# A change to a kernel

A Trainium2 kernel in Tile. Each change is traced through the code before it is run; then its result is given, and at the end why.

## The inputs

From the reference program:

~~~python
D_MODEL = 1024
BATCH = 1
SEQ = 512
DEPTH = 2
DEC_BATCH = 8
DEC_SEQ = 1
PAST_LEN = 4096
PAGE_SIZE = 128
N_META = 16
N_EVEN = (DEPTH + 1) // 2
N_ODD = DEPTH // 2
A_HEADS = 4
A_DK = 128
A_DV = 128
A_W = A_HEADS * A_DK
B_HEADS = 8
B_N = 64
B_W = B_HEADS * B_N
B_DECAY_LORA = 64
B_AAA_LORA = 64
B_GATE_LORA = 128
B_PROJ = 3 * B_W + B_DECAY_LORA + B_AAA_LORA + B_GATE_LORA
EVEN_PROJ = 4 * A_W + B_PROJ
EVEN_MIX = A_W + B_W
RWKV_GN_EPS = 64e-5
C_HEADS = 4
C_DK = 128
C_DV = 256
C_KW = C_HEADS * C_DK
C_VW = C_HEADS * C_DV
C_GATE_LORA = 16
C_GATE_TAU = 16.0
ODD_PROJ = 2 * C_KW + 2 * C_VW + C_GATE_LORA
D_FF = 2816
CHUNK = 32
RMS_EPS = 1e-6
kernel_name = 'hgrn2_rwkv7_gla_macaron_step'
~~~

The reference program's inputs, by name, type and shape:

~~~text
x_prompt: float32 [1, 512, 1024]
x_sample: float32 [8, 1, 1024]
state_hgrn: float32 [1, 8, 4, 128, 128]
state_rwkv: float32 [1, 8, 8, 64, 64]
state_rwkv_shift: float32 [1, 8, 1792]
state_gla: float32 [1, 8, 4, 128, 256]
meta_tokens: float32 [16, 1024]
norm_ffn1: float32 [2, 1024]
ffn1_gate: float32 [2, 1024, 2816]
ffn1_up: float32 [2, 1024, 2816]
ffn1_down: float32 [2, 2816, 1024]
norm_mix: float32 [2, 1024]
even_w_in: float32 [1, 1024, 3840]
hgrn_lb: float32 [1, 512]
hgrn_norm: float32 [1, 512]
rwkv_mu: float32 [1, 1792]
rwkv_w0: float32 [1, 512]
rwkv_w2: float32 [1, 64, 512]
rwkv_a0: float32 [1, 512]
rwkv_a2: float32 [1, 64, 512]
rwkv_g2: float32 [1, 128, 512]
rwkv_kk: float32 [1, 512]
rwkv_ka: float32 [1, 512]
rwkv_rk: float32 [1, 512]
rwkv_ln_w: float32 [1, 512]
rwkv_ln_b: float32 [1, 512]
even_w_out: float32 [1, 1024, 1024]
odd_w_in: float32 [1, 1024, 3088]
gla_gate_up: float32 [1, 16, 512]
gla_gate_b: float32 [1, 512]
gla_norm: float32 [1, 256]
odd_w_out: float32 [1, 1024, 1024]
norm_ffn2: float32 [2, 1024]
ffn2_gate: float32 [2, 1024, 2816]
ffn2_up: float32 [2, 1024, 2816]
ffn2_down: float32 [2, 2816, 1024]
final_norm: float32 [1024]
~~~

## The kernel

This version passes the check below. Parts that the changes do not touch are left out, as marked.

~~~python
import math
from contextlib import ExitStack, contextmanager
from itertools import chain
import numpy as np
import concourse.bass as bass
import concourse.tile as tile
from concourse import mybir
from concourse._compat import with_exitstack
F32 = mybir.dt.float32
F32R = mybir.dt.float32r
U8 = mybir.dt.uint8
AF = mybir.ActivationFunctionType
ALU = mybir.AluOpType
AX = mybir.AxisListType
T = 536
TP = 528
PARTS = [(0, 272), (272, 536)]
NM = 16
NB = 8
D = 1024
NK = 8
DFF = 2816
FT = 22
EPS = 1e-6
GN_EPS = 64e-5
DECAY_C = math.exp(-0.5)
CHUNKS = [(0, 16)] + [(16 + 64 * j, 64) for j in range(8)]
LEVELS = [1, 2, 4, 8, 16, 32, 64]
VECS = [
    ("norm_ffn1", 16), ("norm_mix", 16), ("norm_ffn2", 16), ("final_norm", 8),
    ("hgrn_lb", 4), ("hgrn_norm", 4), ("rwkv_mu", 14), ("rwkv_w0", 4), ("rwkv_a0", 4),
    ("rwkv_kk", 4), ("rwkv_ka", 4), ("rwkv_rk", 4), ("rwkv_ln_w", 4), ("rwkv_ln_b", 4),
    ("gla_gate_b", 4), ("gla_norm", 2),
]
VROW = {}
_r = 0
for _n, _c in VECS:
    VROW[_n] = _r
    _r += _c
NVEC = _r
NT = 6
NBD = 4
HRATE = 0.5
OSTEP = 5
ORATE = 0.45
WPRIO = 60
RS = 6
CF_ID, CF_ONE, CF_BONE, CF_MG, CF_II, CF_RM, CF_END = 0, 128, 256, 384, 896, 1152, 1688
CU_R, CU_G, CU_END = 0, 6 * 256, 6 * 256 + 8 * 128
def const_arrays():
    p = np.arange(128)
    h, t = p // 64, p % 64
    same = h[:, None] == h[None, :]
    row, col = t[:, None], t[None, :]
    eye = np.eye(128, dtype=np.float32)
    cf = np.zeros((128, CF_END), np.float32)
    cf[:, CF_ID:CF_ID + 128] = eye
    cf[:, CF_ONE:CF_ONE + 128] = 1.0
    cf[:, CF_BONE:CF_BONE + 128] = same
    up_strict = same & (row < col)
    up_incl = row <= np.arange(64)[None, :]
    cf[:, CF_MG:CF_MG + 512] = np.concatenate(
        [same & (col < row), up_strict, up_incl, up_strict, up_incl], axis=1)
    cf[:, CF_II:CF_II + 256] = np.concatenate([eye, eye], axis=1)
    rm = np.ones((T,), np.float32)
    for c0, _ in CHUNKS:
        rm[c0] = 0.0
    rm[TP:] = 0.0
    cf[:, CF_RM:CF_RM + T] = rm[None, :]
    cu = np.zeros((128, CU_END), np.float32)
    for i, b in enumerate(LEVELS[:6]):
        low = same & (row // (2 * b) == col // (2 * b)) & ((row // b) % 2 == 1) & ((col // b) % 2 == 0)
        cu[:, CU_R + 256 * i:CU_R + 256 * i + 256] = np.concatenate([low, low.T], axis=1)
    s, u = p[:, None], p[None, :]
    cu[:, CU_G:CU_G + 128] = s == u
    for i, b in enumerate(LEVELS):
        m = (s // (2 * b) == u // (2 * b)) & ((u // b) % 2 == 1) & ((s // b) % 2 == 0)
        cu[:, CU_G + 128 * (i + 1):CU_G + 128 * (i + 2)] = m
    return cf, cu
@with_exitstack
def trunk(ctx, tc, A, O):
    nc = tc.nc
    P = 128
    cnt = [0]
    def til(pool, shape, tag, dt=F32, bufs=None):
        cnt[0] += 1
        kw = {} if bufs is None else {"bufs": bufs}
        return pool.tile(shape, dt, tag=tag, name=f"{tag}_{cnt[0]}", **kw)
    cst = ctx.enter_context(tc.tile_pool(name="cst", bufs=1))
    act = ctx.enter_context(tc.tile_pool(name="act", bufs=1))
    wpool = ctx.enter_context(tc.tile_pool(name="wpool", bufs=3))
    dram = ctx.enter_context(tc.tile_pool(name="dram", bufs=2, space=bass.MemoryType.DRAM))
    rings = {}
    @contextmanager
    def psum(**sizes):
        with ExitStack() as es:
            for tag, n in sizes.items():
                rings[tag] = es.enter_context(tc.tile_pool(name=f"ps{tag}", bufs=n, space=bass.MemoryType.PSUM))
            yield
    def bank(tag="m"):
        return til(rings[tag], [P, 512], tag)
    cf = til(cst, [P, CF_END], "cf")
    cu = til(cst, [P, CU_END], "cu", U8)
    ident = cf[:, CF_ID:CF_ID + P]
    ones = cf[:, CF_ONE:CF_ONE + P]
    bones = cf[:, CF_BONE:CF_BONE + P]
    maskg = cf[:, CF_MG:CF_MG + 512]
    eye2 = cf[:, CF_II:CF_II + 256]
    rmask = cf[:, CF_RM:CF_RM + T]
    epst = til(cst, [P, 2], "epst")
    vcol = til(cst, [P, NVEC], "vcol")
    hh = til(act, [P, NK, T], "hh", F32R)
    hl = til(act, [P, NK, T], "hl", F32R)
    def vec(name, i):
        r = VROW[name] + i
        return vcol[:, r:r + 1]
    def wide(lhsT, rhs, fn, parts=PARTS, tag="m"):
        for a, b in parts:
            ps = bank(tag)
            nc.tensor.matmul(ps[:, :b - a], lhsT, rhs[:, a:b], start=True, stop=True)
            fn(ps[:, :b - a], slice(a, b))
    X = {}
    npool = ctx.enter_context(tc.tile_pool(name="npool", bufs=1))
    def sum_to_rstd(acc, scale, lhs, out):
        def fn(ps, sl):
            nc.scalar.activation(out[:, sl], ps, AF.Sqrt, bias=epst[:, 0:1], scale=scale)
            nc.vector.reciprocal(out[:, sl], out[:, sl])
        wide(lhs, acc, fn)
    def squares(tiles):
        acc = None
        for ap in tiles:
            if acc is None:
                acc = til(npool, [P, T], "acc")
                nc.scalar.activation(acc, ap, AF.Square)
            else:
                sq = til(npool, [P, T], "sq")
                nc.scalar.activation(sq, ap, AF.Square)
                nc.vector.tensor_add(acc, acc, sq)
        return acc
    def norm_split(name, l, sl=slice(0, T)):
        for k in range(NK):
            g = vec(name, 8 * l + k)
            x = X['x'][:, k, sl]
            nc.scalar.activation(hh[:, k, sl], x, AF.Copy, scale=g)
            nc.vector.scalar_tensor_tensor(hl[:, k, sl], x, g, hh[:, k, sl].bitcast(F32), ALU.mult, ALU.subtract)
    def late(make):
        made = []
        def get():
            if not made:
                made.append(make())
            return made[0]
        return get
    def norm_rstd():
        acc = squares([X['x'][:, k] for k in range(NK)])
        def make():
            rstd = til(npool, [P, T], "rstd", bufs=2)
            sum_to_rstd(acc, 1.0 / D, ones, rstd)
            return rstd
        return late(make)
    def norm_in(name, l):
        norm_split(name, l)
        return norm_rstd()
    def unit(w, r0, c0, nk, cuts=1):
        raw = til(wpool, [P, NK, P], "raw", bufs=2)
        hi = til(wpool, [P, NK, P], "whi", F32R, bufs=2)
        lo = til(wpool, [P, NK, P], "wlo", F32R, bufs=2)
        nc.sync.dma_start(raw[:, :nk], w[r0:r0 + nk * P, c0:c0 + P].rearrange("(k p) m -> p k m", p=P))
        with tc.high_priority(WPRIO):
            for i in range(cuts):
                ks = slice(nk * i // cuts, nk * (i + 1) // cuts)
                nc.scalar.copy(hi[:, ks], raw[:, ks])
                nc.vector.tensor_sub(lo[:, ks], raw[:, ks], hi[:, ks].bitcast(F32))
        return hi, lo
    def dense(u, nk, rh, rl, fn, parts=PARTS):
        hi, lo = u
        for a, b in parts:
            ps = bank("d")
            o = ps[:, :b - a]
            for k in range(nk):
                h, l = rh(k)[:, a:b], rl(k)[:, a:b]
                nc.tensor.matmul(o, hi[:, k], h, start=(k == 0), stop=False)
                nc.tensor.matmul(o, hi[:, k], l, start=False, stop=False)
                nc.tensor.matmul(o, lo[:, k], h, start=False, stop=(k == nk - 1))
            fn(o, slice(a, b))
    def proj(w, c0, fn, parts=PARTS, u=None):
        dense(u or unit(w, 0, c0, NK), NK, lambda k: hh[:, k], lambda k: hl[:, k], fn, parts)
    def pair(items, rstd):
        us = [u or unit(w, 0, c0, NK) for w, c0, _, u in items]
        outs = []
        for part in PARTS:
            for u, (_, _, fn, _) in zip(us, items):
                dense(u, NK, lambda k: hh[:, k], lambda k: hl[:, k],
                      lambda ps, sl, fn=fn: outs.append((fn, ps, sl)), [part])
                rstd()
        for fn, ps, sl in outs:
            fn(ps, sl)
    def scaled(out, rstd):
        return lambda ps, sl: nc.vector.tensor_mul(out[:, sl], ps, rstd()[:, sl])
    def ffn(l, pre, rstd, first=None, done=None, start=None):
        wg, wu, wd = A[f"{pre}_gate"][l], A[f"{pre}_up"][l], A[f"{pre}_down"][l]
        with tc.tile_pool(name="ffn", bufs=2) as fp:
            for k0, k1 in ((0, 8), (8, 16), (16, 22)):
                hid = []
                for j in range(k0, k1):
# ... lines 205 to 207 left out
                    if j == 0:
                        us = first or (None, None)
                        pair([(wg, 0, scaled(g, rstd), us[0]), (wu, 0, scaled(uu, rstd), us[1])], rstd)
                        nc.scalar.activation(s, g, AF.Silu)
                    else:
                        proj(wg, 128 * j, scaled(g, rstd))
                        nc.scalar.activation(s, g, AF.Silu)
# ... lines 215 to 220 left out
                    hid.append((fh, fl))
                    if j == 1 and start is not None:
                        start()
                nk = k1 - k0
                fin = done is not None and k1 == FT
                for parts in ([PARTS[:1], PARTS[1:]] if fin else [PARTS]):
                    for m in range(NK):
                        def add(ps, sl, xv=X['x'][:, m]):
                            nc.vector.scalar_tensor_tensor(xv[:, sl], ps, 0.5, xv[:, sl], ALU.mult, ALU.add)
                        dense(unit(wd, 128 * k0, 128 * m, nk, 2 if fin else 1), nk, lambda k: hid[k][0], lambda k: hid[k][1], add,
                              parts)
                        if fin:
                            done(m, parts[0])
    def mix_out(w, part):
        for m in range(NK):
            xv = X['x'][:, m]
            proj(w, 128 * m, lambda ps, sl: nc.vector.tensor_add(xv[:, sl], ps, xv[:, sl]), [part],
                 unit(w, 0, 128 * m, NK, 2))
            yield
    def gla_core(hp, q, k, f, vs, emit_o, s_out, hb):
        nv = len(vs)
        W = 128 * nv
# ... lines 243 to 260 left out
        scores(0)
        yield
        nc.vector.tensor_mul(q[:, 0:TP], q[:, 0:TP], f[:, 0:TP])
        dcur, off = f[:, 0:TP], 0
        for li, b in enumerate(LEVELS):
            scores(li + 1)
            lo = 0 if b <= 8 else NM
            n = (TP - lo) // (2 * b)
            dv2 = (dcur if b <= 8 else dcur[:, -2 * n:]).rearrange("p (n w) -> p n w", w=2)
            qv = q[:, lo:TP].rearrange("p (n w b) -> p n w b", w=2, b=b)
            kv = k[:, lo:TP].rearrange("p (n w b) -> p n w b", w=2, b=b)
# ... lines 272 to 277 left out
            dcur, off = nxt, off + n
            yield
        dch = dcur
        ktm = til(hp, [P, 4, P], "ktm", bufs=hb)
# ... lines 282 to 290 left out
            nc.scalar.copy(vt[:, :, 128 * i:128 * i + 128], pv2)
        mtm = til(hp, [NM, P + W], "mtm", bufs=hb)
        pm = bank()
        nc.tensor.transpose(pm[0:NM, 0:P], k[:, 0:NM], ident)
        for i in range(nv):
            nc.tensor.transpose(pm[0:NM, P + P * i:2 * P + P * i], vs[i][:, 0:NM], ident)
        nc.scalar.copy(mtm, pm[0:NM, :P + W])
        yield
        S = [None]
        s1 = til(hp, [P, W], "S", bufs=5 * hb)
        pk0 = bank()
        nc.tensor.matmul(pk0[:, :W], mtm[:, 0:P], mtm[:, P:P + W], start=True, stop=True)
        nc.scalar.copy(s1, pk0[:, :W])
        S.append(s1)
        for c in range(4):
            pkc = bank()
            nc.tensor.matmul(pkc[:, :W], ktm[:, c], vt[:, c], start=True, stop=True)
            s2 = til(hp, [P, W], "S", bufs=5 * hb)
            nc.vector.scalar_tensor_tensor(s2, S[-1], dch[:, c:c + 1], pkc[:, :W], ALU.mult, ALU.add)
            S.append(s2)
        nc.sync.dma_start(s_out, S[-1])
        yield
        for i in range(nv):
            vsl = slice(128 * i, 128 * i + 128)
            om = bank()
            nc.tensor.matmul(om[:, :NM], mtm[:, P + 128 * i:P + 128 * i + 128], accm, start=True, stop=True)
            emit_o(i, om[:, :NM], slice(0, NM))
            oc = bank()
            ov = oc.rearrange("p (c t) -> p c t", c=4)
            for c in range(4):
                nc.tensor.matmul(ov[:, c], vt[:, c, vsl], acc[:, c], start=True, stop=False)
                nc.tensor.matmul(ov[:, c], S[c + 1][:, vsl], q[:, NM + P * c:NM + P * c + P], start=False, stop=True)
            emit_o(i, oc, slice(NM, TP))
            yield
    def gla_step(hp, q, k, f, vs, emit_o, st_in, st_out, hb, nb):
        nv = len(vs)
        W = 128 * nv
        vtm = til(hp, [NB, W], "vsm", bufs=hb)
        pv = bank()
        for i in range(nv):
            nc.tensor.transpose(pv[0:NB, 128 * i:128 * i + 128], vs[i][:, TP:T], ident)
        nc.scalar.copy(vtm, pv[0:NB, :W])
        dv = til(dram, [NB, W], f"dv{nv}")
        nc.sync.dma_start(dv, vtm)
        dvf = dv.rearrange("b w -> (b w)")
        po = bank()
        for b0 in range(0, NB, nb):
            full = [P, nb, W]
            bs = slice(TP + b0, TP + b0 + nb)
            vb = til(hp, full, "vb", bufs=hb)
            nc.sync.dma_start(vb.rearrange("p b w -> p (b w)"), dvf[b0 * W:(b0 + nb) * W].partition_broadcast(P))
            st = til(hp, full, "st", bufs=hb)
            nc.sync.dma_start(st, st_in[b0:b0 + nb].rearrange("b k v -> k b v"))
            nc.gpsimd.tensor_mul(vb, vb, k[:, bs].unsqueeze(2).to_broadcast(full))
            nc.vector.tensor_mul(st, st, f[:, bs].unsqueeze(2).to_broadcast(full))
            nc.vector.tensor_add(st, st, vb)
            nc.sync.dma_start(st_out[b0:b0 + nb].rearrange("b k v -> k b v"), st)
            for b in range(nb):
                for i in range(nv):
                    c = NB * i + b0 + b
                    nc.tensor.matmul(po[:, c:c + 1], st[:, b, 128 * i:128 * i + 128],
                                     q[:, TP + b0 + b:TP + b0 + b + 1], start=True, stop=True)
            yield
        for i in range(nv):
            emit_o(i, po[:, NB * i:NB * i + NB], slice(TP, T))
    def even_mixer(rstd, xd, left):
        w_in = A["even_w_in"][0]
        c0 = 2048
        right = ExitStack()
        mx = right.enter_context(tc.tile_pool(name="mx", bufs=1, side="right"))
        g2 = til(mx, [P, 512], "g2")
        lg = til(mx, [P, T], "lg")
        shl = til(mx, [P, 14, 9], "shl")
        R = [dict(sl=til(mx, [P, 4, T], f"sl{p}"), r=til(mx, [P, T], f"r{p}"), wc=til(mx, [P, 9], f"wc{p}"),
                  ws=til(mx, [P, NB], f"ws{p}"))
             for p in range(4)]
        oa = [til(mx, [P, T], f"oa{h}") for h in range(4)]
        nc.scalar.dma_start(g2, A["rwkv_g2"][0])
        he = ExitStack()
        hp = he.enter_context(tc.tile_pool(name="hp", bufs=1))
        th = hgrn_thread(hp, rstd, w_in, oa)
        with psum(d=4, m=4):
            with tc.tile_pool(name="etmp", bufs=1, side="right") as tmp:
                rwkv_in(tmp, rstd, w_in, c0, g2, lg, shl, R, th)
        with psum(d=2, m=2, w=4):
            pb = right.enter_context(tc.tile_pool(name="pb", bufs=1, side="right"))
            ts = chain(*(rsample(R[p], p, lambda i: til(npool, [P, T], ("acc", "sq")[i])) for p in range(4)))
            tw = waves(pb, R)
            state = {"h": True}
            late = None
            credit = 0.0
            def late_steps():
                hgrn_norm(oa)
                yield
                for p in range(4):
                    yield from rpost(mx, p, R[p], g2, lg, 0)
            xp = None
            n = 0
            for w in tw:
                n += 1
                if n % RS == 0:
                    next(ts, None)
                if state["h"]:
                    credit += HRATE
                    while credit >= 1.0 and state["h"]:
                        credit -= 1.0
                        if next(th, None) is None:
                            state["h"] = False
                            he.close()
                            xp = left.enter_context(tc.tile_pool(name="xp1", bufs=1))
                            enter(xp, xd)
                elif w >= 6:
                    if late is None:
                        late = late_steps()
                    next(late, None)
            if state["h"]:
                for _ in th:
                    pass
                he.close()
                xp = left.enter_context(tc.tile_pool(name="xp1", bufs=1))
                enter(xp, xd)
            for _ in ts:
                pass
            if late is None:
                late = late_steps()
            for _ in late:
                pass
            for p in (0, 2):
                gens = [rpost(mx, i, R[i], g2, lg, 1) for i in (p, p + 1)]
                while gens:
                    gens = [g for g in gens if next(g, 0) is None]
            for part in PARTS:
                for _ in mix_out(A["even_w_out"][0], part):
                    pass
                norm_split("norm_ffn2", 0, slice(*part))
        right.close()
    def hgrn_norm(oa):
        acc = squares(oa)
        ro = til(npool, [P, T], "rstd", bufs=2)
        sum_to_rstd(acc, 1.0 / 512, ones, ro)
        for k in range(4):
            nc.vector.tensor_mul(oa[k], oa[k], ro)
            gcol = vec("hgrn_norm", k)
            nc.scalar.activation(hh[:, k], oa[k], AF.Copy, scale=gcol)
            nc.vector.scalar_tensor_tensor(hl[:, k], oa[k], gcol, hh[:, k].bitcast(F32), ALU.mult, ALU.subtract)
    def hgrn_thread(hp, rstd, w_in, oa):
        lb = til(hp, [P, 4], "lb")
        oml = til(hp, [P, 4], "oml")
        l4 = vcol[:, VROW["hgrn_lb"]:VROW["hgrn_lb"] + 4]
        pe = til(hp, [P, 4], "pe")
        nc.vector.tensor_sub(pe, l4, l4)
        nc.scalar.activation(pe, pe, AF.Exp)
        rs = til(hp, [P, 4], "rs")
        nc.vector.reciprocal(rs, pe)
        nc.vector.tensor_mul(pe, pe, rs)
        nc.vector.tensor_sub(lb, pe, pe)
        nc.vector.tensor_scalar(oml, lb, -1.0, 1.0, ALU.mult, ALU.add)
        for h in range(4):
            q = til(hp, [P, T], "hq")
            proj(w_in, 128 * h, lambda ps, sl: nc.vector.scalar_tensor_tensor(
                q[:, sl], ps, 128.0 ** -0.5, rstd()[:, sl], ALU.mult, ALU.mult))
            yield 1
            f = til(hp, [P, T], "hf")
            k = til(hp, [P, T], "hk")
            proj(w_in, 512 + 128 * h, scaled(f, rstd))
            nc.scalar.activation(k, f, AF.Sigmoid, scale=-1.0)
            nc.scalar.activation(f, f, AF.Sigmoid)
            nc.vector.tensor_scalar(f, f, oml[:, h:h + 1], lb[:, h:h + 1], ALU.mult, ALU.add)
            nc.scalar.activation(k, k, AF.Copy, scale=oml[:, h:h + 1])
            yield 1
            v = til(hp, [P, T], "hv")
            proj(w_in, 1024 + 128 * h, scaled(v, rstd))
            sv = til(hp, [P, T], "dlev", bufs=1)
            nc.scalar.activation(sv, v, AF.Sigmoid)
            nc.vector.tensor_mul(v, v, sv)
            yield 1
            ga = oa[h]
            proj(w_in, 1536 + 128 * h, scaled(ga, rstd))
            nc.scalar.activation(ga, ga, AF.Sigmoid)
            yield 1
            def emit_o(i, ps, sl):
                nc.vector.tensor_mul(oa[h][:, sl], ps, oa[h][:, sl])
            gens = [gla_step(hp, q, k, f, [v], emit_o, A["state_hgrn"][0, :, h], O["hgrn_sample"][0, :, h], 1, 4),
                    gla_core(hp, q, k, f, [v], emit_o, O["hgrn_prompt"][0, 0, h], 1)]
            while gens:
                gens = [g for g in gens if next(g, 0) is None]
                yield 1
    def rwkv_in(tmp, rstd, w_in, c0, g2, lg, shl, R, th):
        def tt():
            return til(tmp, [P, T], "t", bufs=NT)
        w2a2 = til(tmp, [P, 512], "w2a2")
        nc.scalar.dma_start(w2a2[0:64], A["rwkv_w2"][0])
        nc.scalar.dma_start(w2a2[64:128], A["rwkv_a2"][0])
        lw = til(tmp, [P, T], "lw")
        def shift_in():
            pb = til(tmp, [P, T + 1], "pb", bufs=2)
            nc.gpsimd.memset(pb[:, 0:1], 0.0)
            return pb
        def shifted(m, out, pb=None):
            if pb is None:
                pb = shift_in()
                proj(w_in, c0 + 128 * m, scaled(pb[:, 1:T + 1], rstd))
            nc.scalar.copy(shl[:, m], pb[:, TP:T + 1])
            df = tt()
            nc.gpsimd.tensor_sub(df[:, 0:TP], pb[:, 0:TP], pb[:, 1:TP + 1])
            nc.gpsimd.tensor_sub(df[:, TP:T], shp[:, m], pb[:, TP + 1:T + 1])
            nc.vector.scalar_tensor_tensor(out, df, vec("rwkv_mu", m), pb[:, 1:T + 1], ALU.mult, ALU.add)
        def rows_in(p):
            Q = R[p]
            shifted(p, Q["r"])
            shifted(4 + p, Q["sl"][:, 1])
            shifted(8 + p, Q["sl"][:, 2])
        def prep(p):
            Q = R[p]
            r, bt, k, v, at, wc = Q["r"], Q["sl"][:, 0], Q["sl"][:, 1], Q["sl"][:, 2], Q["sl"][:, 3], Q["wc"]
            ws = Q["ws"]
            ch = slice(128 * p, 128 * p + 128)
            sg = tt()
            wide(w2a2[0:64, ch], lw[0:64],
                 lambda ps, sl: nc.scalar.activation(sg[:, sl], ps, AF.Sigmoid, bias=vec("rwkv_w0", p)))
            a = tt()
# ... lines 512 to 523 left out
            nc.scalar.activation(sg, sg, AF.Exp, scale=-DECAY_C)
            nc.vector.scalar_tensor_tensor(at, nm, -1.0, sg, ALU.mult, ALU.mult)
            w = sg
            nc.scalar.activation(w, cum, AF.Exp, scale=-DECAY_C)
# ... lines 528 to 550 left out
        shifted(12, lw, pbs[0])
        shifted(13, lg, pbs[1])
        nc.scalar.activation(lw[0:64], lw[0:64], AF.Tanh)
        nc.scalar.activation(lg, lg, AF.Sigmoid)
        rows_in(0)
        for p in range(3):
            rows_in(p + 1)
            prep(p)
        for g in range(4):
# ... lines 560 to 567 left out
            nc.sync.dma_start(O["shift_sample"][0, :, 512 * g:512 * g + w], sho[1:9, :w])
        next(th)
        prep(3)
        next(th)
        next(th)
        next(th)
    def rsample(Q, p, buf):
        r, bt, k, v, at = Q["r"], Q["sl"][:, 0], Q["sl"][:, 1], Q["sl"][:, 2], Q["sl"][:, 3]
        full = [P, NB, 64]
        srcs = [at[:, TP:T], Q["ws"], bt[:, TP:T], k[:, TP:T], r[:, TP:T]]
        dr = til(dram, [2, 5, NB, 64], "dr")
        for v0, v1 in ((0, 4), (4, 5)):
# ... lines 580 to 585 left out
            for h in range(2):
                nc.sync.dma_start(dr[h, v0:v1].rearrange("v b j -> b v j"), sm[:, :, 64 * h:64 * h + 64])
        yield 1
        def vec3(i):
            return buf(i)[:, :512].rearrange("p (b j) -> p b j", b=NB)
        def bc(i):
            t = vec3(1)
            for h in range(2):
                src = dr[h, i].rearrange("b j -> (b j)").partition_broadcast(64)
                nc.sync.dma_start(t[64 * h:64 * h + 64].rearrange("p b j -> p (b j)"), src)
            return t
# ... lines 597 to 601 left out
        nc.vector.tensor_reduce(sa, m, AX.X, ALU.add)
        yield 1
        w_ = bc(1)
        nc.gpsimd.tensor_mul(st, st, w_)
        yield 1
        b_ = bc(2)
        nc.gpsimd.tensor_mul(b_, b_, sa.unsqueeze(2).to_broadcast(full))
        nc.gpsimd.tensor_add(st, st, b_)
        yield 1
        k_ = bc(3)
        nc.gpsimd.tensor_mul(k_, k_, v[:, TP:T].unsqueeze(2).to_broadcast(full))
        nc.gpsimd.tensor_add(st, st, k_)
        yield 1
        nc.sync.dma_start(O["rwkv_sample"][0, :, 2 * p:2 * p + 2].rearrange("b h i j -> (h i) b j"), st)
        r_ = bc(4)
        nc.gpsimd.tensor_mul(r_, st, r_)
        nc.vector.tensor_reduce(at[:, TP:T], r_, AX.X, ALU.add)
    def waves(pool, R):
        bd = []
        for i in range(NBD):
            b_ = til(pool, [P, 576], f"bd{i}")
            nc.gpsimd.memset(b_, 0.0)
            bd.append(b_)
        nu = [0]
        S = [None, None]
        sfin = []
        def stage_g(d, ci, U):
            t0, n = CHUNKS[ci]
            U["gm"] = til(pool, [P, 2, 512], "gm", bufs=3)
            U["tm"] = til(pool, [P, 2, 384], "tm", bufs=3)
            U["xx"] = til(pool, [P, 2, 256], "xx", bufs=3)
            U["bd"] = []
            for i in range(2):
                Q = R[2 * d + i]
# ... lines 636 to 654 left out
        def lmask(li):
            return cu[:, CU_R + 256 * li:CU_R + 256 * li + 256].unsqueeze(1).to_broadcast([P, 2, 256])
        def lev_t(U):
            pt = bank("w")
            U["t1"] = til(pool, [P, 2, P], "t1", bufs=2)
            for i in range(2):
                nc.tensor.matmul(pt[:, 128 * i:128 * i + 128], U["gm"][:, i, 128:256], U["xx"][:, i, 0:128],
                                 start=True, stop=True)
            nc.scalar.copy(U["t1"], pt[:, 0:256].rearrange("p (u c) -> p u c", u=2))
        def lev_d(U, li, last):
            pd = bank("w").rearrange("p (u c) -> p u c", u=2)
            xx, t1 = U["xx"], U["t1"]
            for i in range(2):
                if not last:
                    nc.tensor.matmul(pd[:, i, 0:128], xx[:, i, 128:256], t1[:, i], start=True, stop=True)
                nc.tensor.matmul(pd[:, i, 128:256], t1[:, i], xx[:, i, 128:256], start=True, stop=True)
            sl = slice(128, 256) if last else slice(0, 256)
            nc.vector.copy_predicated(xx[:, :, sl], lmask(li)[:, :, sl], pd[:, :, sl])
        def st_p(d, ci, U):
            pp = bank("w")
            first = S[d] is None
            for i in range(2):
                o = pp[:, 128 * i:128 * i + 128]
                nc.tensor.matmul(o, U["gm"][:, i, 320:448], U["tm"][:, i, 256:384], start=True, stop=first)
                if not first:
                    nc.tensor.matmul(o, U["bd"][i][:, 384:512], S[d][:, i], start=False, stop=True)
            U["pp"] = til(pool, [P, 2, P], "pp", bufs=2)
            nc.scalar.copy(U["pp"], pp[:, 0:256].rearrange("p (u c) -> p u c", u=2))
        def st_sa(d, ci, U):
            ps = bank("w")
            for i in range(2):
                nc.tensor.matmul(ps[:, 128 * i:128 * i + 128], U["xx"][:, i, 128:256], U["pp"][:, i],
                                 start=True, stop=True)
            U["sa"] = til(pool, [P, 2, P], "sa", bufs=2)
            nc.scalar.copy(U["sa"], ps[:, 0:256].rearrange("p (u c) -> p u c", u=2))
        def st_s(d, ci, U):
            ps = bank("w")
            first = S[d] is None
            for i in range(2):
                o = ps[:, 128 * i:128 * i + 128]
                nc.tensor.matmul(o, U["tm"][:, i, 128:256], U["tm"][:, i, 256:384], start=True, stop=False)
                nc.tensor.matmul(o, U["tm"][:, i, 0:128], U["sa"][:, i], start=False, stop=True)
            s2 = til(pool, [P, 2, P], f"S{d}", bufs=2)
            src = ps[:, 0:256].rearrange("p (u c) -> p u c", u=2)
            if not first:
                nc.vector.tensor_add(s2, src, S[d])
                src = s2
            for i in range(2):
                nc.scalar.activation(s2[:, i], src[:, i], AF.Copy, scale=R[2 * d + i]["wc"][:, ci:ci + 1])
            U["S0"] = S[d]
            S[d] = s2
        def st_y(d, ci, U):
            t0, n = CHUNKS[ci]
            py = bank("w")
            first = U["S0"] is None
            for i in range(2):
                Q = R[2 * d + i]
                o = py[:, 64 * i:64 * i + n]
                if not first:
                    nc.tensor.matmul(o, U["S0"][:, i], Q["r"][:, t0:t0 + n], start=True, stop=False)
                nc.tensor.matmul(o, U["tm"][:, i, 256:384], U["gm"][:, i, 448:448 + n], start=first, stop=False)
                nc.tensor.matmul(o, U["sa"][:, i], U["gm"][:, i, 256:256 + n], start=False, stop=True)
            for i in range(2):
                nc.scalar.copy(R[2 * d + i]["sl"][:, 3, t0:t0 + n], py[:, 64 * i:64 * i + n])
        prev = None
        for w in range(10):
            A_, B_ = [], []
            cur = None
            if w < 9:
                cur = [dict(), dict()]
                nl = 6 if CHUNKS[w][1] == 64 else 4
                for d in range(2):
                    A_.append(lambda d=d: stage_g(d, w, cur[d]))
                for li in range(1, nl):
                    for d in range(2):
                        A_.append(lambda d=d: lev_t(cur[d]))
                    for d in range(2):
                        A_.append(lambda d=d, li=li: lev_d(cur[d], li, li == nl - 1))
            if prev is not None:
                for fn in (st_p, st_sa, st_s, st_y):
                    for d in range(2):
                        B_.append(lambda d=d, fn=fn: fn(d, w - 1, prev[d]))
            if B_ and A_:
                order = [B_[0], B_[1], A_[0], B_[2], B_[3], B_[4], B_[5], B_[6], A_[1], B_[7]] + A_[2:]
            else:
                order = B_ + A_
            for fn in order:
                fn()
                yield w
            prev = cur
        for d in range(2):
            for i in range(2):
                p = 2 * d + i
                ps = bank("w")
                nc.tensor.transpose(ps[:, :P], S[d][:, i], ident)
                so = til(pool, [P, 64], "so", bufs=2)
                for h in range(2):
                    nc.scalar.copy(so[64 * h:64 * h + 64], ps[64 * h:64 * h + 64, 64 * h:64 * h + 64])
                nc.sync.dma_start(O["rwkv_prompt"][0, 0, 2 * p:2 * p + 2].rearrange("h i j -> (h i) j"), so)
    def rpost(pool, p, Q, g2, lg, part):
        a, b = PARTS[part]
        n = b - a
        r, k, v, y = (z[:, a:b] for z in (Q["r"], Q["sl"][:, 1], Q["sl"][:, 2], Q["sl"][:, 3]))
        def tt():
            return til(pool, [P, 272], "t", bufs=4)[:, :n]
        def over(lhsT, rhs, fn):
            wide(lhsT, rhs, lambda ps, sl: fn(ps), [(0, n)], "w")
        yc = tt()
        over(bones, y, lambda ps: nc.vector.scalar_tensor_tensor(yc, ps, -1.0 / 64, y, ALU.mult, ALU.add))
        yield
        sq = tt()
        nc.scalar.activation(sq, yc, AF.Square)
        over(bones, sq, lambda ps: nc.scalar.activation(y, ps, AF.Sqrt, bias=epst[:, 1:2], scale=1.0 / 64))
        yield
        nc.vector.reciprocal(y, y)
        nc.vector.scalar_tensor_tensor(r, r, vec("rwkv_rk", p), k, ALU.mult, ALU.mult)
        over(bones, r, lambda ps: nc.vector.tensor_mul(sq, ps, v))
        nc.vector.tensor_mul(yc, yc, y)
        yield
        nc.vector.tensor_scalar(yc, yc, vec("rwkv_ln_w", p), vec("rwkv_ln_b", p), ALU.mult, ALU.add)
        nc.vector.tensor_add(yc, yc, sq)
        over(g2[:, 128 * p:128 * p + 128], lg[:, a:b], lambda ps: nc.vector.tensor_mul(yc, ps, yc))
        nc.scalar.copy(hh[:, 4 + p, a:b], yc)
        nc.vector.tensor_sub(hl[:, 4 + p, a:b], yc, hh[:, 4 + p, a:b].bitcast(F32))
    def odd_mixer(rstd, xd, left):
        w_in = A["odd_w_in"][0]
        with ExitStack() as es:
            mx = es.enter_context(tc.tile_pool(name="gx", bufs=1, side="right"))
            es.enter_context(psum(d=3, m=5))
            inner = ExitStack()
            qp = inner.enter_context(tc.tile_pool(name="gq", bufs=1, side="right"))
            hp = inner.enter_context(tc.tile_pool(name="gp", bufs=1, side="right"))
            oall = til(mx, [P, NK, T], "goall")
            gup = til(mx, [16, 512], "gup")
            nc.scalar.dma_start(gup, A["gla_gate_up"][0])
            gd = til(mx, [P, T], "gd")
            def gproj(h):
                q = til(qp, [P, T], "hq", bufs=4)
                def qscaled(ps, sl):
                    nc.vector.scalar_tensor_tensor(q[:, sl], ps, 128.0 ** -0.5, rstd()[:, sl], ALU.mult, ALU.mult)
                if h == 0:
                    pair([(w_in, 2048, scaled(gd, rstd), None), (w_in, 0, qscaled, None)], rstd)
                else:
                    proj(w_in, 128 * h, qscaled)
                yield 1
                f = til(qp, [P, T], "hf", bufs=4)
                e = til(mx, [P, T], "og", bufs=2)
                gb = vec("gla_gate_b", h)
                def gate(ps, sl):
                    nc.scalar.activation(e[:, sl], ps, AF.Abs, bias=gb)
                    nc.vector.tensor_scalar(f[:, sl], ps, gb, 0.0, ALU.add, ALU.min)
                wide(gup[:, 128 * h:128 * h + 128], gd[0:16], gate)
                nc.scalar.activation(e, e, AF.Exp, scale=-1.0)
                nc.scalar.activation(e, e, AF.Ln, bias=1.0)
                nc.vector.tensor_sub(f, f, e)
                nc.scalar.activation(f, f, AF.Exp, scale=1.0 / 16.0)
                k = til(qp, [P, T], "hk", bufs=4)
                proj(w_in, 512 + 128 * h, scaled(k, rstd))
                yield 1
                vs = []
                for i in range(2):
                    v = til(qp, [P, T], f"hv{i}", bufs=4)
                    proj(w_in, 1024 + 256 * h + 128 * i, scaled(v, rstd))
                    vs.append(v)
                    yield 1
                H[h] = q, k, f, vs
            def gcore(h):
                q, k, f, vs = H[h]
                def emit_o(i, ps, sl):
                    nc.scalar.copy(oall[:, 2 * h + i, sl], ps)
                return (gla_step(hp, q, k, f, vs, emit_o, A["state_gla"][0, :, h], O["gla_sample"][0, :, h], 2, 2),
                        gla_core(hp, q, k, f, vs, emit_o, O["gla_prompt"][0, 0, h], 2))
            sog = {}
            def gates(hs):
                for h in hs:
                    for i in range(2):
                        og = til(mx, [P, T], "og", bufs=2)
                        proj(w_in, 2064 + 256 * h + 128 * i, scaled(og, rstd))
                        s = til(mx, [P, T], "sog", bufs=8)
                        nc.scalar.activation(s, og, AF.Silu)
                        sog[2 * h + i] = s
                        yield 1
            def gpost(h, part):
                sl = slice(*part)
                n = part[1] - part[0]
                sq = [til(mx, [P, 272], "gsq", bufs=4)[:, :n] for _ in range(2)]
                for i in range(2):
                    nc.scalar.activation(sq[i], oall[:, 2 * h + i, sl], AF.Square)
                nc.vector.tensor_add(sq[0], sq[0], sq[1])
                ro = sq[1]
                wide(ones, sq[0], lambda ps, _: nc.scalar.activation(ro, ps, AF.Sqrt, bias=epst[:, 0:1],
                                                                    scale=1.0 / 256), [(0, n)])
                nc.vector.reciprocal(ro, ro)
                for i in range(2):
# ... lines 849 to 851 left out
                    nc.vector.scalar_tensor_tensor(o, o, vec("gla_norm", i), sog[k][:, sl], ALU.mult, ALU.mult)
            def split(h, part):
                sl = slice(*part)
                for k in (2 * h, 2 * h + 1):
                    nc.scalar.copy(hh[:, k, sl], oall[:, k, sl])
                    nc.vector.tensor_sub(hl[:, k, sl], oall[:, k, sl], hh[:, k, sl].bitcast(F32))
            def drain(*gens):
                gens = list(gens)
                while gens:
                    gens = [g for g in gens if next(g, "end") != "end"]
            H = {}
            drain(gproj(0))
            fill = chain(gproj(1), gproj(2), gproj(3), gates([0, 1, 2, 3]))
            live = {}
            credit = 0.0
            done = 0
            t = 0
            while done < 4:
                if t % OSTEP == 0 and t // OSTEP < 4:
                    h = t // OSTEP
                    while h not in H:
                        next(fill)
                    live[h] = list(gcore(h))
                for h in list(live):
                    live[h] = [g for g in live[h] if next(g, "end") != "end"]
                    if not live[h]:
                        del live[h]
                        done += 1
                        if done == 4:
                            inner.close()
                            xp = left.enter_context(tc.tile_pool(name="xp2", bufs=1))
                            enter(xp, xd)
                            for _ in fill:
                                pass
                        while 2 * h + 1 not in sog:
                            next(fill)
                        for part in PARTS:
                            gpost(h, part)
                            if done == 4:
                                for g in range(4):
                                    split(g, part)
                credit += ORATE
                while credit >= 1.0:
                    credit -= 1.0
                    next(fill, None)
                t += 1
        with psum(d=4, m=4):
            for part in PARTS:
                for _ in mix_out(A["odd_w_out"][0], part):
                    pass
                norm_split("norm_ffn2", 1, slice(*part))
    def leave(left):
        xd = til(dram, [P, NK, T], "xd", bufs=2)
        nc.sync.dma_start(xd, X['x'])
        left.close()
        return xd
    def enter(xp, xd):
        X['x'] = til(xp, [P, NK, T], "xT")
        nc.sync.dma_start(X['x'], xd)
    def load(ld):
# ... lines 912 to 917 left out
        for j in range(5):
            n = 128 if j < 4 else 24
            xr = til(ld, [P, D], "xr", bufs=5)
            if j == 0:
                nc.sync.dma_start(xr[0:16], A["meta_tokens"])
                nc.sync.dma_start(xr[16:128], A["x_prompt"][0, 0:112])
            elif j < 4:
                nc.sync.dma_start(xr, A["x_prompt"][0, 128 * j - 16:128 * j + 112])
            else:
                nc.sync.dma_start(xr[0:16], A["x_prompt"][0, 496:512])
                nc.sync.dma_start(xr[16:24], A["x_sample"].rearrange("b o d -> (b o) d"))
# ... lines 929 to 935 left out
        def columns(rows, r0, n):
            pv = bank()
            nc.tensor.transpose(pv[:, :n], rows[0:n], ident[0:n, 0:n])
            nc.scalar.copy(vcol[:, r0:r0 + n], pv[:, :n])
        columns(vin, 0, 16)
        for j, (xr, n) in enumerate(xrows):
            for g in range(2):
# ... lines 943 to 948 left out
                if g == 0:
                    nc.scalar.copy(dst, ptv[:, :, :n])
                else:
                    nc.vector.tensor_copy(dst, ptv[:, :, :n])
            if j == 2:
                norm_split("norm_ffn1", 0, slice(*PARTS[0]))
        norm_split("norm_ffn1", 0, slice(*PARTS[1]))
        for j, (xr, n) in enumerate(xrows):
            sq = til(ld, [P, D], "sqr", bufs=2)
            nc.scalar.activation(sq[0:n], xr[0:n], AF.Square, accum_out=ss[0:n, j:j + 1])
        def make():
            nc.scalar.activation(ss, ss, AF.Sqrt, bias=epst[:, 0:1], scale=1.0 / D)
            nc.vector.reciprocal(ss, ss)
            rstd = til(npool, [P, T], "rstd", bufs=2)
            for j, (xr, n) in enumerate(xrows):
                rb = til(ld, [P, P], "rb", bufs=2)
                nc.vector.tensor_copy(rb[0:n], ss[0:n, j:j + 1].to_broadcast([n, P]))
                pr = bank()
                nc.tensor.matmul(pr[:, :n], rb[0:n], ident[0:n, 0:n], start=True, stop=True)
                nc.scalar.copy(rstd[:, 128 * j:128 * j + n], pr[:, :n])
            return rstd
        def rest():
            nc.sync.dma_start(cf[:, 256:CF_END], A["cf"][:, 256:CF_END])
            for name, rows in VECS[1:]:
                r = VROW[name] - 16
                src = A[name]
                if len(src.shape) == 1:
                    v2 = src.rearrange("(r c) -> r c", c=P)
                else:
                    v2 = src.rearrange("l (r c) -> (l r) c", c=P)
                nc.sync.dma_start(vrow[r:r + rows], v2)
# ... lines 980 to 982 left out
            nc.vector.tensor_copy(cu, cus)
        return us, late(make), rest
    left = ExitStack()
    xp = left.enter_context(tc.tile_pool(name="xp0", bufs=1))
    X['x'] = til(xp, [P, NK, T], "xT")
    with psum(d=4, m=4):
        with tc.tile_pool(name="ld", bufs=1, side="right") as ld:
# ... lines 990 to 1000 left out
    with psum(d=4, m=4):
        with tc.tile_pool(name="fin", bufs=1, side="right") as fin:
# ... lines 1003 to 1007 left out
            ssp = til(fin, [NB, NK], "ssp")
            def rows(k, part):
                js = (0, 1) if part == PARTS[0] else (2, 3)
                jl = slice(js[0], js[1] + 1)
                ck = slice(128 * k, 128 * k + 128)
# ... lines 1013 to 1020 left out
                if k == NK - 1:
                    scale_out(js)
                if part == PARTS[0]:
                    return
                pq = bank()
# ... lines 1026 to 1036 left out
            def scale_out(js):
                tot = til(fin, [P, 2], "tot", bufs=2)
                nc.vector.tensor_reduce(tot, sp[:, js[0]:js[1] + 1], AX.X, ALU.add)
                nc.scalar.activation(tot, tot, AF.Sqrt, bias=epst[:, 0:1], scale=1.0 / D)
                nc.vector.reciprocal(tot, tot)
                nc.vector.tensor_scalar_mul(yt[:, js[0]], yt[:, js[0]], tot[:, 0:1])
                nc.scalar.activation(yt[:, js[1]], yt[:, js[1]], AF.Copy, scale=tot[:, 1:2])
                for j in js:
                    nc.sync.dma_start(O["y_prompt"][0, 128 * j:128 * j + 128], yt[:, j])
            ffn(1, "ffn2", norm_rstd(), done=rows)
    left.close()
_INS = ["x_prompt", "x_sample", "state_hgrn", "state_rwkv", "state_rwkv_shift", "state_gla", "meta_tokens",
# ... lines 1049 to 1052 left out
_OUTS = [("y_prompt", (1, 512, 1024)), ("y_sample", (8, 1, 1024)), ("hgrn_prompt", (1, 1, 4, 128, 128)),
# ... lines 1054 to 1056 left out
def kernel(**inputs):
    import numpy as _np
    import concourse.bacc as _bacc
    import concourse.tile as _tile
    from concourse import mybir as _mybir
    from concourse.bass_utils import run_bass_kernel_spmd as _run
    nc = _bacc.Bacc("TRN2", target_bir_lowering=False, num_devices=1)
    arrays, ins, outs = {}, {}, {}
    cf, cu = const_arrays()
    for name in _INS + ["cf", "cu"]:
        a = cf if name == "cf" else cu if name == "cu" else _np.ascontiguousarray(inputs[name])
        arrays[f"in_{name}_dram"] = a
        ins[name] = nc.dram_tensor(f"in_{name}_dram", a.shape, _mybir.dt.from_np(a.dtype), kind="ExternalInput").ap()
    for i, (name, shape) in enumerate(_OUTS):
        outs[name] = nc.dram_tensor(f"out_{i}_dram", shape, _mybir.dt.float32, kind="ExternalOutput").ap()
# ... lines 1072 to 1076 left out
~~~

## The check

Each version is built for the chip and then run in the instruction-level simulator with its race detector on. The run must end, and the outputs must be finite and agree with the reference within bounds. A version can fail by a data race, a semaphore race, a deadlock, NaN or inf, wrong values, a read of memory that it has not written, or a refusal by the build. The simulator fills memory that was never written with NaN and refuses most reads of bytes that still belong to an earlier tile. Tile gives a tile its slot at its first write; tiles of one tag take their slots in the order in which the code first writes them, while other ready work may be reordered; a deadlock over slots is found when the kernel is built.

## Change 1, to the kernel above

~~~diff
--- before.py
+++ after.py
@@ -45,6 +45,7 @@
 ORATE = 0.45
 WPRIO = 60
 RS = 6
+LATE = [(0, 272), (272, 464), (464, 536)]
 CF_ID, CF_ONE, CF_BONE, CF_MG, CF_II, CF_RM, CF_END = 0, 128, 256, 384, 896, 1152, 1688
 CU_R, CU_G, CU_END = 0, 6 * 256, 6 * 256 + 8 * 128
 def const_arrays():
@@ -382,8 +383,12 @@
             def late_steps():
                 hgrn_norm(oa)
                 yield
-                for p in range(4):
-                    yield from rpost(mx, p, R[p], g2, lg, 0)
+                for span in LATE:
+                    for p in (0, 2):
+                        gens = [rpost(mx, i, R[i], g2, lg, *span) for i in (p, p + 1)]
+                        while gens:
+                            gens = [g for g in gens if next(g, 0) is None]
+                            yield
             xp = None
             n = 0
             for w in tw:
@@ -409,16 +414,10 @@
                 he.close()
                 xp = left.enter_context(tc.tile_pool(name="xp1", bufs=1))
                 enter(xp, xd)
-            for _ in ts:
-                pass
             if late is None:
                 late = late_steps()
-            for _ in late:
+            for _ in chain(ts, late):
                 pass
-            for p in (0, 2):
-                gens = [rpost(mx, i, R[i], g2, lg, 1) for i in (p, p + 1)]
-                while gens:
-                    gens = [g for g in gens if next(g, 0) is None]
             for part in PARTS:
                 for _ in mix_out(A["even_w_out"][0], part):
                     pass
@@ -751,8 +750,7 @@
                 for h in range(2):
                     nc.scalar.copy(so[64 * h:64 * h + 64], ps[64 * h:64 * h + 64, 64 * h:64 * h + 64])
                 nc.sync.dma_start(O["rwkv_prompt"][0, 0, 2 * p:2 * p + 2].rearrange("h i j -> (h i) j"), so)
-    def rpost(pool, p, Q, g2, lg, part):
-        a, b = PARTS[part]
+    def rpost(pool, p, Q, g2, lg, a, b):
         n = b - a
         r, k, v, y = (z[:, a:b] for z in (Q["r"], Q["sl"][:, 1], Q["sl"][:, 2], Q["sl"][:, 3]))
         def tt():
~~~

### Trace

1. The diff, hunk by hunk.
 - Constant `LATE = [(0, 272), (272, 464), (464, 536)]`: column spans of T = 536.
 - `late_steps`: instead of four sequential `rpost(..., 0)`, it runs all three spans, with row tiles in pairs (0,1) and (2,3). It yields once per round. It touches `R[p]["r"]`, `R[p]["sl"]`, tag "t" (bufs 4) in `mx`, PSUM tag "w", `hh` and `hl`.
 - The drain becomes `for _ in chain(ts, late)`, and the explicit part 1 loop is removed.
 - `rpost` takes `a, b` in place of `part`. Its tile stays `[P, 272]`, cut to `n`.

2. Shapes and names. Span widths are 272, 192 and 72, so each fits the `[P, 272]` tile and a 512-column bank. The only visible `rpost` callers are the changed ones. `chain` is imported. All operands keep their engine and memory, and space does not grow.

3. Tag "t" slots. Each `rpost` makes two tiles, `yc` and `sq`. A pair in lockstep makes yc0, yc1, sq0, sq1, which is four tiles for four slots. The next pair's first writes follow every use of the earlier pair in the code. The removed part 1 loop already interleaved in pairs. No cyclic wait over slots appears.

4. What `rpost` needs for a span. It reads `y = Q["sl"][:, 3]` at columns a:b. That tile serves two roles: before `st_y` it holds `at` from `prep`, and `nc.scalar.copy(R[2 * d + i]["sl"][:, 3, t0:t0 + n], ...)` in `st_y` turns it into the output. Chunk ci ≥ 1 covers 16+64(ci−1) for 64 columns. Chunk 4 ends at 272, chunk 5 is 272:336, chunk 6 is 336:400, chunk 7 is 400:464, chunk 8 is 464:528. `fn(d, w - 1, prev[d])` runs chunk w−1 in wave w. Span 0 is therefore ready after wave 5, span 1 after wave 8's `st_y`, and span 2 after wave 9's.

5. When does the code call span 1? The only gate is `elif w >= 6`, with `next(late, None)` once per wave item. Counts per wave: wave 0 has 2 + 3·4 = 14 items. Waves 1 to 8 have 2 + 5·4 + 8 = 30 each, and wave 9 has 8. Cumulative: 14 after wave 0, 164 after wave 5, 194 after wave 6, 254 after wave 8.

6. Is the hgrn thread possibly slow enough to delay `late`? Visible yields per head: 4 projections, then the pair of generators. `gla_core` shows 1 + 7 + 1 + 1 + 1 = 11 yields, so 12 rounds and 16 yields per head, 64 in all. At least four are used in `rwkv_in`. At `HRATE` 0.5 the remaining 60 plus the ending call take about 122 items, inside wave 4. Parts of `gla_core` and `rwkv_in` are left out. One extra yield per level would still end the thread near item 178, in wave 6. Delaying span 1 past wave 8 would need about twice the visible yields per head. So `late` starts at or near wave 6's first item.

7. `late` by hand. Call 1 runs `hgrn_norm`. `rpost` has three yields, so a pair takes four rounds, the last one ending both. Calls 2–5 are span 0 pair (0,1) and calls 6–9 pair (2,3). Call 10 starts span 1 pair (0,1). Calls 14–17 are span 1 pair (2,3), and calls 18–25 are span 2. With the start at wave 6 item 1, all 25 calls fit in wave 6's 30 items.

8. What exists at call 10? Wave 6's order is B0, B1, A0, B2..B6, A1, B7, then levels. After item 10, `st_y` of chunk 5 has been issued for both d (B6, B7), so columns 272:336 are right. `stage_g` of chunk 6 (A0 and A1) has also been issued. Columns 336:464 still hold `at`, as `st_y` for chunks 6 and 7 belongs to waves 7 and 8. The old code avoided this: part 1 ran only after the wave loop ended.

9. Does the dependency tracking rescue this? It orders accesses by the order in which the code creates them. A read created before the `st_y` write is ordered before it, so it returns the old `at`. There is no unordered pair, hence no race, and the bytes were written by `prep`, so this is not an unwritten read.

10. What `rpost` writes back. At call 11 `nc.scalar.activation(y, ps, AF.Sqrt, ...)` replaces columns 272:464 of `sl[:, 3]` by a standard deviation. At call 12 `nc.vector.reciprocal(y, y)` inverts it, and `r` is overwritten with `r * rk * k`. At call 13 `hh` and `hl` receive a result built from `at`. Span 2 does the same to 464:536. All this precedes wave 7's `stage_g` for chunk 7 and wave 8's for chunk 8, and `st_y` of chunk 6 then reads the ruined `r`. The `y_prompt` values for those tokens are certain to be wrong.

11. Do the later waves stay finite? Most of `stage_g` is left out, but chunks 7 and 8 need `at` for the solve, and `st_p` and `lev_t` use the resulting `gm` and `bd`. The true `at` is a normalized vector times `exp(-DECAY_C * ...)`, hence at most about 0.1 per element. The replacement is 1/sqrt(var + 64e-5), equal across a head, between about 8 and 39.5. It also lacks the decay that offsets the inverse decay which `wc` in `st_s` implies for the key side.

12. Growth estimate. The levels form the inverse of a unit triangular 64×64 block whose strict part is now near rank one, with coefficients of several units or more. Its far entries are products of up to about 63 factors. With factors averaging about e^0.9 an entry reaches about e^57. Chunk 8 repeats this on a state already grown, giving over e^110, past the fp32 limit near e^88. With real decay the missing offset makes it far larger. An infinity times the zeros of the block-diagonal tiles in the next matmul is NaN. That reaches `S[d]` and then `O["rwkv_prompt"]`.

13. Sample columns. Span 2 reads `at[:, TP:T]`, which `rsample` writes at its end. By item 182 about 30 `next(ts)` calls have run against roughly 20 to 28 needed, with some lines unseen. This is probably in order, and it changes nothing above.

14. Tail order. `chain(ts, late)` finishes samples before any leftover late steps, which would suit a late generator held back. Since the generator is exhausted in wave 6, the tail adds nothing, and `mix_out` then reads the wrong `hh` and `hl`.

15. Weighing. The fault is certain on every schedule: spans 1 and 2 run in wave 6, before chunks 6 to 8 are finished, and destroy their inputs. Outputs are at least wrong. Because the corrupted `at` feeds the triangular solve and the carried state, overflow to inf and NaN in `rwkv_prompt` is the likelier first report. Finite but wrong values are the alternative if the growth stays lower than estimated.

Verdict before the run: it produces NaN or inf (chance of passing: 3 in 100).

### Result

The version produced NaN or inf.

~~~text
NonfiniteError: w_1502_9366 has 4 nonfinite elements, 0.01220703125%
~~~

## Trying a fix

Steps 8 and 10 found the fault. `w_1502_9366` bears the PSUM tag `w`; 4 elements at 0.01220703125% mean 32768 = 128·256, likely one `[:, 0:256]` view of a wave bank. Each span must wait for its last chunk's `st_y`, span 2 for `ts` too.

~~~diff
--- before.py
+++ after.py
@@ -46,5 +46,5 @@
 WPRIO = 60
 RS = 6
-LATE = [(0, 272), (272, 464), (464, 536)]
+LATE = [(0, 272, 6), (272, 464, 9), (464, 536, 10)]
 CF_ID, CF_ONE, CF_BONE, CF_MG, CF_II, CF_RM, CF_END = 0, 128, 256, 384, 896, 1152, 1688
 CU_R, CU_G, CU_END = 0, 6 * 256, 6 * 256 + 8 * 128
@@ -384,7 +384,9 @@
                 hgrn_norm(oa)
                 yield
-                for span in LATE:
+                for a, b, ready in LATE:
+                    while state["w"] < ready:
+                        yield
                     for p in (0, 2):
-                        gens = [rpost(mx, i, R[i], g2, lg, *span) for i in (p, p + 1)]
+                        gens = [rpost(mx, i, R[i], g2, lg, a, b) for i in (p, p + 1)]
                         while gens:
                             gens = [g for g in gens if next(g, 0) is None]
@@ -393,4 +395,5 @@
             n = 0
             for w in tw:
+                state["w"] = w
                 n += 1
                 if n % RS == 0:
@@ -417,4 +420,5 @@
             if late is None:
                 late = late_steps()
+            state["w"] = 10
             for _ in chain(ts, late):
                 pass
~~~

Span 1 now starts in wave 9, after wave 8 issued `st_y` for chunk 7, and touches no column of chunk 8. Span 2 starts only in the tail, after wave 9 and after `chain` has exhausted `ts`. Tag `t` still sees four tiles per pair, and no space is added. The remaining risk is a second fault in the paired span 0 steps among the waves, or in left-out lines, which seems small. Chance of passing: 90 in 100.

The patched version passed the check.

The run confirms that the gate on `state["w"]` closes the fault; the patched version was not run on a chip. It cures: the wait is placed where the operands become final. What it gives up is overlap: `late` idles from span 0's end to wave 9, and 464:536 is handled only after the wave loop. The 6 for span 0 repeats `elif w >= 6` and was not tested alone.

## Why change 1 failed

The rule comes from the code: `rpost` on a span may run only after the `st_y` of the last chunk in it, because it reads the output that `st_y` puts in `sl[:, 3]`, and overwrites `sl[:, 3]` and `r`, which the waves still read for later chunks. For columns 528:536 `rsample` takes the place of the waves. Before the change, part 1 ran after the wave loop, and inside the loop part 0 touched only columns below 272, complete after wave 5. A chip would execute the same ordered arithmetic on the same wrong operands, so it would be harmed (not run).

The trace in hindsight. The forecast of the result was right. Steps 5, 7, 8 and 10 decided it; their counts (14, 164, 194, 254; 25 calls; call 10 after B7) recount correctly.

Step 11 is false in "at most about 0.1 per element": a unit vector over 64 elements has rms 0.125 and may reach 1. Step 15 is false in taking NaN in `rwkv_prompt` for the likelier first report: the message names a tag `w` tile.

Steps 11 and 12 rested on left-out parts of `prep` and `stage_g`, and e^57 was an estimate. Step 6 depended partly on left-out `gla_core` and `rwkv_in`. The failing run fits that growth overflowing but does not show the route. Step 13's doubt about sample order is settled for span 2 in the patched version, which starts that span only after `chain` has run `ts` to its end.

To carry over. When a post-processing step that overwrites its inputs is moved into a producer loop in column spans, check for each span that every producer of its columns has written them, and that no later stage still needs the old contents of what it overwrites, at the earliest iteration the gate allows.
